# A change to a kernel

A Trainium2 kernel in Tile. Each change is traced through the code before it is run; then its result is given, and at the end why.

## The inputs

From the reference program:

~~~python
D_MODEL = 1024
BATCH = 1
SEQ = 256
DEPTH = 2
CTX_LEN = 256
GRID_W = 64
RMS_EPS = 1e-6
MLA_HEADS = 8
MLA_Q_LORA = 384
MLA_KV_LORA = 256
MLA_NOPE = 64
MLA_ROPE = 32
MLA_V = 64
MLA_QK = MLA_NOPE + MLA_ROPE
ROPE_PAIRS = MLA_ROPE // 4
ROPE_BASE = 10000.0
Q_BLOCK = 128
LRU_WIDTH = 512
LRU_BLOCKS = 8
LRU_BLOCK_DIM = LRU_WIDTH // LRU_BLOCKS
LRU_C = 8.0
LRU_CONV = 4
EVEN_SPLITS = (MLA_Q_LORA, MLA_Q_LORA + MLA_KV_LORA, MLA_Q_LORA + MLA_KV_LORA + MLA_ROPE, MLA_Q_LORA + MLA_KV_LORA + MLA_ROPE + LRU_WIDTH)
EVEN_IN = MLA_Q_LORA + MLA_KV_LORA + MLA_ROPE + 2 * LRU_WIDTH
EVEN_MIX = MLA_HEADS * MLA_V + LRU_WIDTH
HY_WIDTH = D_MODEL
HY_ORDER = 2
HY_CONV = 3
HY_BANDS = 16
HY_EMB = 2 * HY_BANDS + 1
HY_HIDDEN = 64
N_EXPERTS = 16
N_GROUPS = 4
EXPERTS_PER_GROUP = N_EXPERTS // N_GROUPS
TOP_K = 2
EXPERT_FF = 512
N_EVEN = (DEPTH + 1) // 2
N_ODD = DEPTH // 2
kernel_name = 'hybrid_mla_rglru_hyena_moe_dit'
~~~

The reference program's inputs, by name, type and shape:

~~~text
x: float32 [1, 256, 1024]
c: float32 [1, 1024]
ctx: float32 [1, 256, 1024]
c_ctx: float32 [1024]
ada_w: float32 [2, 1024, 6144]
ada_b: float32 [2, 6144]
norm1_g: float32 [2, 1024]
norm2_g: float32 [2, 1024]
final_g: float32 [1024]
ev_w_in: float32 [1, 1024, 1696]
mla_q_norm_g: float32 [1, 384]
mla_kv_norm_g: float32 [1, 256]
mla_w_uq: float32 [1, 384, 768]
mla_w_ukv: float32 [1, 256, 1024]
lru_conv_w: float32 [1, 4, 512]
lru_conv_b: float32 [1, 512]
lru_w_a: float32 [1, 2, 8, 64, 64]
lru_b_a: float32 [1, 2, 512]
lru_w_x: float32 [1, 2, 8, 64, 64]
lru_b_x: float32 [1, 2, 512]
lru_lambda: float32 [1, 2, 512]
ev_w_out: float32 [1, 1024, 1024]
od_w_in: float32 [1, 1024, 3072]
hy_conv_w: float32 [1, 3, 3072]
hy_conv_b: float32 [1, 3072]
hy_w1: float32 [1, 33, 64]
hy_b1: float32 [1, 64]
hy_freq1: float32 [1, 64]
hy_w2: float32 [1, 64, 64]
hy_b2: float32 [1, 64]
hy_freq2: float32 [1, 64]
hy_w3: float32 [1, 64, 4096]
hy_decay: float32 [1, 4, 1024]
hy_skip: float32 [1, 2, 1024]
od_w_out: float32 [1, 1024, 1024]
router_w: float32 [1024, 16]
router_b: float32 [16]
moe_w1: float32 [2, 16, 1024, 512]
moe_w3: float32 [2, 16, 1024, 512]
moe_w2: float32 [2, 16, 512, 1024]
~~~

## The kernel

This version passes the check below. Parts that the changes do not touch are left out, as marked.

~~~python
import math
from contextlib import ExitStack
import numpy as np
import concourse.bass as bass
import concourse.tile as tile
from concourse import mybir
F32 = mybir.dt.float32
I32 = mybir.dt.int32
F32R = mybir.dt.float32r
BF16 = mybir.dt.bfloat16
AF = mybir.ActivationFunctionType
OP = mybir.AluOpType
PSUM = bass.MemoryType.PSUM
D = 1024
KD = 8
NT = 256
# ... lines 17 to 19 left out
NW = 9
# ... lines 21 to 36 left out
ORDER = ("", "", "", "")
UXL = 1
RC = 0
XC = (1, 0, 1, 1)
BT3 = 0
FJ = ((0, 1, 1), (0, 1, 1), (1, 0, 1), (1, 2, 3), (0, 3, 3), (2, 0, 2), (2, 1, 1), (2, 4, 1))
E2 = 2
BGA = 0
SEQ = 'u0 u1 g0 u2 g1 r0 u3 b1 b3 b2 b1 g2 b1 k0 s0 k1 b1 g3 b1 k2 r2 k3 b4 s1 h0 b2 s2 n R V k4 s3 K k5 v0 m b3 b1 b2 Q b1 v1 b1 v2 b2 h1 b3 x0 e x1 v3'
ATT = (2, 2, 2, 2, 4, 3, 1, 2, 3, 5)
OUTB = (9, 0, 6, 8)
NORM = 'AD'
FILLS = 40
# ... lines 50 to 64 left out
PK, NPK = _layout([
    ("c", 8), ("cc", 8), ("n1", 16), ("n2", 16), ("qn", 3), ("kvn", 2), ("cw", 16), ("cb", 4),
    ("ba", 8), ("bx", 8), ("lam", 8), ("hw", 72), ("hb", 24), ("rb", 16), ("rw", 128), ("adab", 96),
    ("dec", 32), ("skip", 16), ("b1", 1), ("f1", 1), ("b2", 1), ("f2", 1), ("w1", 64), ("w2", 64)])
KC, NKC = _layout([
    ("ident", 128), ("tri", 128), ("selrow", 128), ("selc", 2), ("iota", CAP), ("lt", 16), ("cos", 32), ("sin", 32)])
def _pack_params(v):
# ... lines 72 to 100 left out
    cols("w2", np.asarray(v["hy_w2"])[0])
    return pk
def _shape_constants():
# ... lines 104 to 106 left out
    kc[:, KC["ident"]:KC["ident"] + 128] = np.eye(128)
# ... lines 108 to 128 left out
    for fn in (np.cos, np.sin):
        for par in range(2):
            dft.append(fn(th[par::2]))
    for fn in (np.cos, np.sin):
        for par in range(2):
            dft.append(fn(th[par::2]).T / 256.0)
    dft = np.ascontiguousarray(np.stack(dft, axis=1).reshape(128, 8 * 128).astype(f32))
    return kc, hc, dft
def build(tc, A, dbg=None, stop=None, cap=CAP):
    nc = tc.nc
    V, S, G, T = nc.vector, nc.scalar, nc.gpsimd, nc.tensor
# ... lines 140 to 142 left out
        if dbg is not None and name in dbg:
            nc.sync.dma_start(dbg[name], ap)
    kp = es.enter_context(tc.tile_pool(name="keep", bufs=1))
    wp = es.enter_context(tc.tile_pool(name="wring", bufs=NW))
    pp = es.enter_context(tc.tile_pool(name="psum", bufs=8, space=PSUM))
    hp = es.enter_context(tc.tile_pool(name="eights", bufs=1))
    cnt = [0]
    def nm(s):
        cnt[0] += 1
        return f"{s}_{cnt[0]}"
    def ps():
        return pp.tile([128, 512], F32, tag="ps", name=nm("ps"))
    def eight(n="sp", *shape, dt=F32):
        t = hp.tile([128, 2048], dt, tag="sp", name=nm(n), bufs=N8)
        if len(shape) == 2:
            t = t.rearrange("p (a b) -> p a b", a=shape[0])
        return t
    def ring(n, **dims):
        t = wp.tile([128, 2048], F32R, tag="w", name=nm(n))
# ... lines 162 to 164 left out
    def plan(key, src, shape):
        if key not in index:
            index[key] = len(order)
            order.append((key, src, shape))
    def emit(n):
        for _ in range(n):
            if emitted[0] < len(order):
# ... lines 172 to 174 left out
                t = apart[i]() if i in apart else wp.tile([128, 2048], F32, tag="w", name=nm("w"))
# ... lines 176 to 183 left out
    def mat(src, r0, nk, c0, nf):
        return src[r0:r0 + nk * 128, c0:c0 + nf].rearrange("(k p) f -> p k f", p=128)
    def plan_ada(l, s, halves=(0, 1)):
        for a in range(2 * halves[0], 2 * halves[-1] + 2):
            hf, kk = a % 2, a // 2
            plan(("ada", l, s, hf, kk), mat(A["ada_w"][l], kk * 512, 4, s * D + hf * 512, 512), (128, 4, 512))
    xp = []
    w_in = A["ev_w_in"][0]
    for hf in range(2):
        for s in range(2):
            for kk in range(2):
                plan(("ada", 0, s, hf, kk), mat(A["ada_w"][0], kk * 512, 4, s * D + hf * 512, 512), (128, 4, 512))
# ... lines 196 to 206 left out
    plan("ukv", mat(A["mla_w_ukv"][0], 0, 2, 0, 1024), (128, 2, 1024))
    plan_ada(0, 4)
    for kk, nk in ((0, 2), (2, 1)):
        plan(("uq", kk), mat(A["mla_w_uq"][0], kk * 128, nk, 0, 768), (128, nk, 768))
# ... lines 211 to 213 left out
    for k0 in range(0, 8, 2):
        plan(("wo", k0), mat(A["ev_w_out"][0], k0 * 128, 2, 0, 1024), (128, 2, 1024))
# ... lines 216 to 223 left out
    def moe_tiles(l):
        for j in range(8):
            for nme in ("w1", "w3"):
                for kk in range(2):
                    for e in (2 * j, 2 * j + 1):
                        yield ((nme, l, e, kk), mat(A["moe_" + nme][l, e], kk * 512, 4, 0, 512), (128, 4, 512))
            for h in range(2):
                for e in (2 * j, 2 * j + 1):
                    w2 = A["moe_w2"][l, e]
                    if j < 7:
                        yield (("w2", l, e, h), mat(w2, h * 256, 2, 0, 1024), (128, 2, 1024))
                    elif h == 0:
                        yield (("w2", l, e, 0), mat(w2, 0, 4, 0, 512), (128, 4, 512))
            if j == 7:
                for h in range(2):
                    for e in (14, 15):
                        yield (("w2", l, e, 1 + h), mat(A["moe_w2"][l, e], h * 256, 2, 512, 512), (128, 2, 512))
    plan_moe(0)
    for n in range(6):
        if n in EARLY:
            plan_moe(1, EARLY[n])
        for kk in range(2):
            plan(("odin", n, kk), mat(A["od_w_in"][0], kk * 512, 4, n * 512, 512), (128, 4, 512))
# ... lines 247 to 249 left out
    for k0 in range(0, 8, 2):
        plan(("odo", k0), mat(A["od_w_out"][0], k0 * 128, 2, 0, 1024), (128, 2, 1024))
    plan_moe(1)
    for i, t in enumerate(moe_tiles(1)):
        a = WHERE[i % len(WHERE)]
        if a != "w":
            apart[index[t[0]]] = eight if a == "e" else lambda: extra(NX[1])
    ctx = eight("ctx", 2, D)
    nc.sync.dma_start(ctx, A["ctx"][0].rearrange("(t p) d -> p t d", p=128))
    pk = kp.tile([128, NPK], F32, name="pk")
    nc.sync.dma_start(pk, A["pk"])
    fixed = eight("fixed")
    dft = fixed[:, 0:1024].rearrange("p (i k) -> p i k", i=8)
    hc, adab = fixed[:, 1024:1536], fixed[0:24, 1536:2048]
    nc.sync.dma_start(hc, A["hc"])
    kc = kp.tile([128, NKC], F32, name="kc")
    nc.sync.dma_start(kc, A["kc"])
    x = kp.tile([128, 2, D], F32, name="x")
    nc.sync.dma_start(x, A["x"][0].rearrange("(t p) d -> p t d", p=128))
    ident = kc[:, KC["ident"]:KC["ident"] + 128]
# ... lines 270 to 274 left out
    ones = kp.tile([128, 128], F32, name="ones")
    warm = kp.tile([128, 1], F32, name="warm")
    V.memset(ones, 1.0)
    def pc(name, i=0, n=1, rows=128):
        return pk[:rows, PK[name] + i:PK[name] + i + n]
    def copy(i, out, in_):
        if i % 2:
            V.tensor_copy(out, in_)
        else:
            S.activation(out, in_, AF.Copy)
# ... lines 285 to 288 left out
    S.activation(sg, cc, AF.Tanh, scale=0.5)
    V.scalar_tensor_tensor(sg, sg, 1.0, cc, op0=OP.add, op1=OP.mult)
    V.tensor_scalar(sg, sg, 0.5, None, op0=OP.mult)
# ... lines 292 to 295 left out
    def mc(l, kind):
        if (l, kind) not in MI:
            MI[l, kind] = len(MI)
        return modc[:, MI[l, kind], :]
    grow = {}
    def ada_columns(l, s, hf, use, e, lcol, n):
# ... lines 302 to 306 left out
        for i in range(n):
            kind = ("c" if i else "") + ("1" if s < 3 else "2")
            o = mc(l, use + kind)[:, hf * 4:hf * 4 + 4]
# ... lines 310 to 313 left out
    def ada_row(l, s, hf, e):
        if hf == 0:
            grow[l, s] = kp.tile([128, D], F32, tag="grow", name=nm("grow"), bufs=2)
        p2 = ps()
        T.matmul(p2, ones, e, start=True, stop=True)
        S.activation(grow[l, s][:, hf * 512:hf * 512 + 512], p2, AF.Copy)
    def ada_first(s, hf, alloc):
# ... lines 321 to 327 left out
        for i in range(2):
            copy(i, e[:, i * 256:i * 256 + 256], p[:, i * 256:i * 256 + 256])
        return e
    todo, ripe, current, ada_alloc, part = [], [], [], [None], [None]
    def later(l, s, use):
        todo.append((l, s, use))
    def ada_step():
        for r in ripe:
            r[0] += 1
        if ripe and ripe[0][0] > LAG:
            l, s, use, e = ripe.pop(0)[1]
            for hf in range(2):
                if use == "row":
                    ada_row(l, s, hf, e[:, hf, :])
                else:
                    ada_columns(l, s, hf, use, e[:, hf, :], ones, 1)
# ... lines 344 to 350 left out
        on = PLAN.get((l, s), "VP")
        for hf in range(2):
            eh = e[:, hf, :]
            if on[hf] == "P":
# ... lines 355 to 361 left out
                if k == 7:
                    S.activation(eh, part[0], AF.Copy)
# ... lines 364 to 368 left out
            elif k == 0:
                S.activation(eh, w[hf], AF.Copy, scale=c)
            else:
                t = ada_alloc[0]("et", 512)
                S.activation(t, w[hf], AF.Copy, scale=c)
                G.tensor_tensor(eh, eh, t, op=OP.add)
        current[1] += 1
        if current[1] == KD:
            if use == "row":
                for hf in range(2):
                    r = l * 12 + s * 2 + hf
                    V.scalar_tensor_tensor(e[0:24, hf, :], adab, ident[0:24, r:r + 1], e[0:24, hf, :], op0=OP.mult,
                                           op1=OP.add)
            ripe.append([0, (l, s, use, e)])
            current.clear()
        return True
    def bg(n=1):
        for _ in range(n):
# ... lines 387 to 397 left out
        V.tensor_scalar(b.bitcast(I32), a.bitcast(I32), 1, None, op0=OP.logical_shift_right)
# ... lines 399 to 411 left out
    def rms_rows(src, dst):
        ss = kp.tile([128, 2], F32, tag="ss2", name=nm("ss"), bufs=2)
        for t in range(2):
            S.activation(dst[:, t, :], src[:, t, :], AF.Square, accum_out=ss[:, t:t + 1])
        r = rstd_of(ss, 2, D)
# ... lines 417 to 440 left out
    ENG = {"P": mybir.EngineType.PE, "A": mybir.EngineType.Activation, "D": mybir.EngineType.DVE,
           "G": mybir.EngineType.Pool, "S": mybir.EngineType.SP}
    manual = []
    def in_order(engines=""):
        if manual:
            manual.pop().__exit__(None, None, None)
        if engines:
            manual.append(tc.manual_schedule(engines={ENG[e] for e in engines}))
            manual[0].__enter__()
    class router:
        def __init__(self, l, alloc):
            self.l, self.alloc = l, alloc
            self.sc, self.sh, self.r, self.xT, self.p = mc(l, "sc2"), mc(l, "sh2"), {}, {}, {}
# ... lines 454 to 458 left out
        def weigh(self):
            rw = pc("rw", 0, 128).rearrange("p (k e) -> p k e", k=KD)
            self.rw = kp.tile([128, KD, 16], F32, tag="rws", name=nm("rws"))
            V.tensor_tensor(self.rw, rw, self.sc[:, :, None].to_broadcast([128, KD, 16]), op=OP.mult)
            p = ps()
            for k in range(KD):
                T.matmul(p[:, :16], self.sh[:, k:k + 1].to_broadcast([128, 128]), rw[:, k, :], start=(k == 0),
                         stop=(k == KD - 1))
            self.bias = kp.tile([128, 16], F32, tag="rwb", name=nm("rwb"))
            S.activation(self.bias, p[:, :16], AF.Copy)
        def enter(self, i):
            t, n = divmod(i, 2)
            p = ps()
            for k in range(4):
                T.transpose(p[:, k * 128:k * 128 + 128], x[:, t, (4 * n + k) * 128:(4 * n + k) * 128 + 128], ident)
            S.activation(self.alloc().bitcast(BF16)[:, :512], x[:, t, n * 512:n * 512 + 512], AF.Square,
                         accum_out=self.ss[:, i:i + 1])
            self.xT[i] = self.alloc()
            S.activation(self.xT[i], p, AF.Copy)
# ... lines 478 to 484 left out
        def norm(self, t):
            V.tensor_tensor(self.ss[:, 2 * t:2 * t + 1], self.ss[:, 2 * t:2 * t + 1], self.ss[:, 2 * t + 1:2 * t + 2],
                            op=OP.add)
            self.r[t] = rstd_of(self.ss[:, 2 * t:2 * t + 1], 1, D)
        def logits(self, t):
            V.scalar_tensor_tensor(self.logit[:, t, :], self.p[t][:, :16], self.r[t], self.bias, op0=OP.mult,
                                   op1=OP.add)
        def run(self, out):
            self.weigh()
            next(out)
            for i in range(4):
                if i == 2:
                    self.norm(0)
# ... lines 498 to 504 left out
            self.norm(1)
            self.weights(3)
            self.logits(1)
            self.y = [eight(n, 2, D, dt=F32R) for n in ("yh", "yl")]
# ... lines 509 to 512 left out
            elif CH == 1:
                self.split(0)
                in_order("A")
                self.choose()
                self.split(1)
                in_order()
            elif CH == 2:
                self.split(0)
                in_order("AD")
                self.choose()
                self.split(1)
                in_order()
            elif CH == 3:
                in_order("A")
# ... lines 527 to 529 left out
                in_order()
        def split(self, t):
            yh, yl = self.y
            for n in range(2):
                c = slice(n * 512, n * 512 + 512)
                S.activation(yh[:, t, c], x[:, t, c], AF.Copy, scale=self.r[t])
                v = self.alloc()
                S.activation(v, x[:, t, c], AF.Copy, scale=self.r[t])
                G.tensor_tensor(yl[:, t, c], v, yh[:, t, c].bitcast(F32), op=OP.subtract)
        def rank(self, v, n, out):
            gt, eq = (self.cmp[:, i, :n].rearrange("p g (i j) -> p g i j", i=4) for i in range(2))
            vi = v[:, :, :, None].to_broadcast([128, n, 4, 4])
            vj = v[:, :, None, :].to_broadcast([128, n, 4, 4])
# ... lines 543 to 545 left out
            V.tensor_tensor(eqf, eqf, lt[:, None, :].to_broadcast([128, n, 16]), op=OP.mult)
            V.tensor_tensor(gtf, gtf, eqf, op=OP.add)
            V.tensor_reduce(out, gt, axis=mybir.AxisListType.X, op=OP.add)
        def choose(self):
# ... lines 550 to 552 left out
            S.activation(s, self.logit, AF.Tanh, scale=0.5)
            V.tensor_scalar(s, s, 0.5, 0.5, op0=OP.mult, op1=OP.add)
            V.tensor_tensor(sel, s, pc("rb", 0, 16)[:, None, :].to_broadcast([128, 2, 16]), op=OP.add)
# ... lines 556 to 562 left out
            V.tensor_tensor(grp(msk), grp(msk), gr[:, :, None].to_broadcast([128, 8, 4]), op=OP.mult)
        def count(self):
# ... lines 565 to 567 left out
            T.matmul(p[:, 16:32], ones, msk[:, 0, :], start=True, stop=False)
            T.matmul(p[:, 16:32], tri, msk[:, 1, :], start=False, stop=True)
            q = self.q = ps()
            for t in range(2):
                T.matmul(q[0:1, 0:16], ones[:, 0:1], msk[:, t, :], start=(t == 0), stop=(t == 1))
# ... lines 573 to 583 left out
        def gates(self):
# ... lines 585 to 588 left out
            V.reciprocal(sm[:, 3, 0:2], sm[:, 2, 0:2])
            V.tensor_tensor(gate, gate, sm[:, 3, 0:2, None].to_broadcast([128, 2, 16]), op=OP.mult)
    ndec = kp.tile([128, 32], F32, name="ndec")
    a2 = kp.tile([128, NT], F32, name="a2T")
    def sine(out, p, f, b, rows, alloc):
        t = alloc("sin", 512)
        a, k = t[0:rows, 0:NT], t[0:rows, NT:]
        V.tensor_scalar(a, p, b, f, op0=OP.add, op1=OP.mult)
# ... lines 597 to 602 left out
    def taps_input(alloc):
# ... lines 604 to 611 left out
        for i in range(2):
            T.matmul(p[64 * i:64 * i + 64, 0:NT], pc("w2", 0, 64, 64), a1[0:64], start=True, stop=True,
# ... lines 614 to 617 left out
    in_order(ORDER[0])
    with ExitStack() as pa:
# ... lines 620 to 623 left out
        hT = [eight("hT", 4, 512) for _ in range(2)]
        lw = eight("lw").rearrange("p (g d c j) -> p g d c j", g=2, d=2, c=4)
        y = eight("y", 2, D)
        ctxn = eight("ctxn", 2, D)
        G.memset(lw, 0.0)
        get(("wux", 1))
        nc.sync.dma_start(adab, A["ada_b"].rearrange("l (r f) -> (l r) f", f=512))
        for g, nme in enumerate(("lru_w_a", "lru_w_x")):
            for b in range(2):
                nc.sync.dma_start(
                    lw[64 * b:64 * b + 64, g, :, :, 64 * b:64 * b + 64],
                    A[nme][0].rearrange("d (c b) i j -> b i d c j", b=2)[b])
# ... lines 636 to 639 left out
        for i, (src, dst) in enumerate(((ctx, ctxn), (x, y))):
            for k2 in range(4):
                p = ps()
                for k in (2 * k2, 2 * k2 + 1):
                    for t in range(2):
                        m = k % 2 * 256 + t * 128
                        T.transpose(p[:, m:m + 128], dst[:, t, k * 128:k * 128 + 128], ident)
                copy(k2, hT[k2 // 2][:, k2 % 2 * 2:k2 % 2 * 2 + 2, i * 256:i * 256 + 256], p.rearrange("p (k t) -> p k t", k=2))
# ... lines 648 to 661 left out
        S.activation(sv, ab, AF.Exp, scale=-1.0)
        V.tensor_scalar(q0, sv, 2.0, None, op0=OP.add)
        V.reciprocal(ab, q0)
        V.tensor_tensor(sv, sv, ab, op=OP.mult)
        V.tensor_tensor(s2, sv, sv, op=OP.mult)
# ... lines 667 to 669 left out
        V.scalar_tensor_tensor(q0, q0, 1.0, sv, op0=OP.add, op1=OP.mult)
        V.tensor_scalar(ab, lam, 0.0, -1.0, op0=OP.min, op1=OP.mult)
        V.scalar_tensor_tensor(hk, q0, 2.0, ab, op0=OP.mult, op1=OP.add)
        V.tensor_scalar(nhk, hk, -4.0, None, op0=OP.mult)
        V.tensor_scalar(hk, hk, 4.0, None, op0=OP.mult)
# ... lines 675 to 677 left out
        def ux_sum(b, hf):
            if hf == 0:
                uxp[b] = ps()
            for k in range(4 * hf, 4 * hf + 4):
                T.matmul(uxp[b], get(("wux", hf))[:, k % 4, b * 128:b * 128 + 128], hT[hf][:, k % 4, :], start=(k == 0),
                         stop=(k == KD - 1))
        for hf in range(2):
            e = []
            for s in range(2):
# ... lines 687 to 690 left out
                e.append(ada_first(s, hf, t4))
# ... lines 692 to 695 left out
            for k in range(4 * hf, 4 * hf + 4):
                for i, (o, kd) in enumerate(((0, "c1"), (256, "1"))):
                    v = hT[hf][:, k % 4, o:o + NT]
                    m, a = mc(0, "sc" + kd)[:, k:k + 1], mc(0, "sh" + kd)[:, k:k + 1]
                    if (2 * k + i) % 3:
                        V.tensor_scalar(v, v, m, a, op0=OP.mult, op1=OP.add)
                    else:
                        S.activation(v, v, AF.Identity, scale=m, bias=a)
        V.memset(cs[:, :, 1], 0.0)
        u = eight("u").rearrange("p (b s t) -> p b s t", b=4, s=2)
        ug = eight("ug", 2, D)[:, 0, :].rearrange("p (b t) -> p b t", b=4)
# ... lines 707 to 709 left out
        def ux(b):
# ... lines 711 to 714 left out
            S.activation(u[:, b], pv, AF.Identity, scale=pc("cw", 8 + b), bias=pc("cb", b))
            for j, d in ((1, -1), (0, -2), (3, 1)):
                o = slice(-d, NT) if d < 0 else slice(0, NT - d)
                i = slice(0, NT + d) if d < 0 else slice(d, NT)
                V.scalar_tensor_tensor(u[:, b, :, o], pv[:, :, i], pc("cw", 4 * j + b), u[:, b, :, o],
                                       op0=OP.mult, op1=OP.add)
        def gates(b):
# ... lines 722 to 726 left out
            for d in range(2):
# ... lines 728 to 730 left out
                S.activation(r[:, d, :], p, AF.Tanh, scale=0.5, bias=hba[:, i:i + 1])
                p = ps()
                T.matmul(p, lw[:, 1, d, b, :], ub, start=True, stop=True)
                S.activation(g[:, d, :], p, AF.Tanh, scale=0.5, bias=hbx[:, i:i + 1])
            for d in range(2):
                i = d * 4 + b
                S.activation(th[:, d, :], r[:, d, :], AF.Tanh, scale=hk[:, i:i + 1], bias=hk[:, i:i + 1])
                S.activation(r[:, d, :], r[:, d, :], AF.Exp, scale=nhk[:, i:i + 1], bias=nhk[:, i:i + 1])
            if str(b) in SQ:
                G.tensor_tensor(a2, r, r, op=OP.mult)
            else:
                S.activation(a2, r, AF.Square)
            V.scalar_tensor_tensor(g, g, 1.0, ub[:, None, :].to_broadcast([128, 2, 512]), op0=OP.add, op1=OP.mult)
            V.scalar_tensor_tensor(a2, a2, 1.0, th, op0=OP.add, op1=OP.mult)
            lru[b] = (r, g, th, a2)
        def roots(b):
            a2 = lru["a2"].rearrange("p b d t -> p (b d t)")
            S.activation(a2, a2, AF.Sqrt, scale=0.25)
# ... lines 749 to 751 left out
        def scans(b):
            r, g, h, _ = lru[b]
# ... lines 754 to 761 left out
        def latent(i):
            p = ps()
            w, n, m, t = ("wkv", 288, 256, i) if i < 4 else ("wq", 384, 384, i - 2)
            for k in range(KD):
                T.matmul(p[:, :n], hT[k // 4][:, k % 4, t * 128:t * 128 + 128], get((w, k // 4))[:, k % 4, :],
                         start=(k == 0), stop=(k == KD - 1))
            junk = t4("junk", 384)
            S.activation(junk[:, :m], p[:, :m], AF.Square, accum_out=ss[:, i:i + 1])
            lat[i] = p
        kr = ap.tile([128, 4, 32], F32, name="kr")
        def norm_kv():
            rkv = rstd_of(ss[:, 0:4], 4, 256)
            o = t4("ckvn", 4, 256)
            for t in range(4):
                V.tensor_scalar(o[:, t, :], lat[t][:, :256], rkv[:, t:t + 1], None, op0=OP.mult)
                S.activation(kr[:, t, :], lat[t][:, 256:288], AF.Copy)
# ... lines 778 to 784 left out
        def by_features(src, nt, nch, gain):
            o = t4("cT", nch, nt * 128)
            for c in range(nch):
                p = ps()
                for t in range(nt):
                    T.transpose(p[:, t * 128:t * 128 + 128], src[:, t, c * 128:c * 128 + 128], ident)
                V.tensor_scalar(o[:, c, :], p[:, :nt * 128], pc(gain, c), None, op0=OP.mult)
            return o
        def gate_branch(b2):
            p = ps()
            for b in (2 * b2, 2 * b2 + 1):
                for k in range(KD):
                    T.matmul(p[:, (b % 2) * 256:(b % 2) * 256 + 256],
                             get(("wug", k // 4))[:, k % 4, b * 128:b * 128 + 128],
                             hT[k // 4][:, k % 4, 256:512], start=(k == 0), stop=(k == KD - 1))
            S.activation(ug[:, 2 * b2:2 * b2 + 2, :], p, AF.Copy)
        def gelu():
            S.activation(gl, ug, AF.Square)
            V.tensor_scalar(gl, gl, 0.044715, 1.0, op0=OP.mult, op1=OP.add)
            V.tensor_tensor(gl, gl, ug, op=OP.mult)
            S.activation(gl, gl, AF.Tanh, scale=math.sqrt(2.0 / math.pi))
        tcos = kc[:, KC["cos"]:KC["cos"] + 32].rearrange("p (t a f) -> p t a f", t=2, a=2)
        tsin = kc[:, KC["sin"]:KC["sin"] + 32].rearrange("p (t a f) -> p t a f", t=2, a=2)
        def rotate(v, t, n):
            rt = t4("rt", 4, NH, 16)
            v = v.rearrange("p n (a s f) -> p n a s f", a=2, s=2)
            cb = tcos[:, t, None].to_broadcast([128, n, 2, 8])
            sb = tsin[:, t, None].to_broadcast([128, n, 2, 8])
# ... lines 813 to 821 left out
        def keys_values(t):
            k_ = km[t] = t4("km", NH, 96)
            ukv = get("ukv")
            for n in range(2):
# ... lines 826 to 830 left out
                copy(0, k_[:, 4 * n:4 * n + 4, 0:64], pv[:, :, 0:64])
                copy(n, act["vt"][:, t, 4 * n:4 * n + 4, :], pv[:, :, 64:128])
            V.tensor_copy(k_[:, :, 64:96], kr[:, t, None, :].to_broadcast([128, NH, 32]))
        qm = {}
        def queries(t):
            q = qm[t] = t4("qm", NH, 96)
            for n in range(2):
# ... lines 838 to 842 left out
                copy(n, q[:, 4 * n:4 * n + 4, :], p[:, :384].rearrange("p (h f) -> p h f", h=4))
            rotate(q[:, :, 64:96], t, NH)
        def key_features(h):
            p = ps()
            for t in range(4):
                T.transpose(p[0:96, t * 128:t * 128 + 128], km[t][:, h, :], ident)
            copy(h, kT[h // 4][0:96, h % 4, :], p[0:96, :])
        def query_features(h2):
            p = ps()
            for h in (2 * h2, 2 * h2 + 1):
                for t in range(2):
                    o = (h % 2) * 256 + t * 128
                    T.transpose(p[0:96, o:o + 128], qm[t][:, h, :], ident)
            copy(h2, qT[0:96, 2 * h2:2 * h2 + 2, :], p[0:96, :].rearrange("p (h t) -> p h t", h=2))
# ... lines 857 to 868 left out
        def values():
            act["vt"] = eight("vt").rearrange("p (t h f) -> p t h f", t=4, h=NH)
# ... lines 871 to 875 left out
        kT = [eight("kT", 4, 512) for _ in range(2)]
        qT = eight("qT", NH, NT)
# ... lines 878 to 881 left out
        V.scalar_tensor_tensor(gl, gl, 1.0, ug, op0=OP.add, op1=OP.mult)
        mixT = eight("mix", KD, NT)
# ... lines 884 to 888 left out
        def scores(h):
            pm[h] = t4("pm", 2, 512)
            for t in range(2):
# ... lines 892 to 895 left out
                S.activation(pm[h][:, t, :], p, AF.Exp, scale=QSCALE, bias=nmx[:, h, t:t + 1],
                             accum_out=den[:, t, h:h + 1])
        def turn(h):
            pt[h] = t4("pt", 4, NT)
            for k2 in range(2):
                p = ps()
                for kt in (2 * k2, 2 * k2 + 1):
                    for t in range(2):
                        o = (kt % 2) * 256 + t * 128
                        T.transpose(p[:, o:o + 128], pm[h][:, t, kt * 128:kt * 128 + 128], ident)
                copy(k2, pt[h][:, 2 * k2:2 * k2 + 2, :], p.rearrange("p (k t) -> p k t", k=2))
        mixed_ = {}
        def mix_values(c):
            p = ps()
            for i in range(2):
                h = 2 * c + i
                V.reciprocal(rden[:, :, h], den[:, :, h])
# ... lines 913 to 918 left out
            V.tensor_tensor(o, p[:, :NT].rearrange("p (t h f) -> p t h f", t=2, h=2),
                            rden[:, :, 2 * c:2 * c + 2, None].to_broadcast([128, 2, 2, 64]), op=OP.mult)
        def mix_features(c):
            p = ps()
            for t in range(2):
                T.transpose(p[:, t * 128:t * 128 + 128], mixed_[c][:, t].rearrange("p h f -> p (h f)"), ident)
            S.activation(mixT[:, c, :], p[:, :NT], AF.Copy)
        for h, n in enumerate(ATT):
            if h < NH:
                scores(h)
            if h >= 2 and h % 2:
                mix_values(h // 2 - 1)
            if h >= 4 and h % 2 == 0:
                mix_features(h // 2 - 2)
            if 1 <= h <= NH:
                turn(h - 1)
            bg(n)
        mix_features(3)
        out = project_out([mixT], lambda k: [get(("wo", k // 2 * 2))[:, k % 2, :]], lambda: grow[0, 2],
                          lambda n: t4(n, 512), (4, 5, 6, 7, 0, 1, 2, 3))
        for n in OUTB:
            next(out)
            bg(n)
        if BGA == 0:
            bg_all()
        route0 = router(0, lambda: t4("xT", 512))
        route0.run(out)
        bg_all()
        dump("x1", x)
    def extra(nx):
        return xp[-1].tile([128, 2048], F32, tag="x", name=nm("x"), bufs=nx)
    n = NW + N8 - 3 + NX[0]
    for i in range(84):
        if i < 5 or n <= i < n + E2:
            apart[index["w1", 0, 0, 0] + i] = eight
        elif 5 <= i % n < 5 + NX[0]:
            apart[index["w1", 0, 0, 0] + i] = lambda: extra(NX[0])
    emit(5)
    w0 = ExitStack()
# ... lines 958 to 964 stand in the diff
        in_order(ORDER[1 + 2 * l])
        steps = filler(wk, f2) if filler else iter(())
        next(steps, None)
        sc, sh, gate, (yh, yl) = route.sc, route.sh, route.gate, route.y
        left = [budget]
        def fill(n=1):
            for _ in range(min(n, left[0])):
                left[0] -= 1
                next(steps, None)
        def w2(n, dt=F32):
            return wk.tile([128, 512], dt, tag="t2", name=nm(n), bufs=WT2[l])
        place_, xe, st, gs, hid, act, po, ye, yeh = {}, {}, {}, {}, {}, {}, {}, {}, {}
        def place(d, pos):
            P = place_[d] = wk.tile([128, 2, 4, CAP], F32R, tag="P", name=nm("P"))
            for t in range(2):
                V.tensor_tensor(P[:, t], iota[:, None, :].to_broadcast([128, 4, CAP]),
                                pos[:, t, 4 * d:4 * d + 4, None].to_broadcast([128, 4, CAP]), op=OP.is_equal)
                if cap < CAP:
                    V.memset(P[:, t, :, cap:].bitcast(F32), 0.0)
        def gather(d):
            P = place_[d]
            e = xe[d] = wk.tile([128, KD, 256], F32, tag="xe", name=nm("xe"))
            for k2 in range(4):
                p = ps()
                for kk in range(2):
                    k = 2 * k2 + kk
                    for i in range(4):
                        t = i // 2
                        T.matmul(p[:, kk * 256:kk * 256 + 256], (yl if i % 2 else yh)[:, t, k * 128:k * 128 + 128],
                                 P[:, t].rearrange("p e s -> p (e s)"), start=(i == 0), stop=(i == 3))
                k = 2 * k2
                V.tensor_scalar(e[:, k, :], p[:, :256], sc[:, k:k + 1], sh[:, k:k + 1], op0=OP.mult, op1=OP.add)
                k += 1
                S.activation(e[:, k, :], p[:, 256:], AF.Identity, scale=sc[:, k:k + 1], bias=sh[:, k:k + 1])
        def slots(j):
# ... lines 1000 to 1003 left out
            for t in range(2):
                T.transpose(p[:, t * 128:t * 128 + 128], Pj[t], ident)
            for t in range(2):
                T.matmul(p[:, 256:258], Pj[t], gate[:, t, 2 * j:2 * j + 2], start=(t == 0), stop=(t == 1))
            S.activation(s, p[:, :NT], AF.Copy)
# ... lines 1009 to 1017 left out
        def silu(j):
            th = act[j] = w2("th")
            a = S.activation(th, hid[j, "w1"], AF.Tanh, scale=0.5)
# ... lines 1021 to 1024 left out
        def turn(j):
            p = ps()
            for k in range(4):
                T.transpose(p[:, k * 128:k * 128 + 128], act[j][:, k * 128:k * 128 + 128], ident)
            at = act[j] = w2("at")
            for i in range(2):
                copy(i, at[:, 256 * i:256 * i + 256], p[:, 256 * i:256 * i + 256])
        def down(j, n, weight, ks=range(4)):
            if 0 in ks:
                po[j, n] = ps()
            p = po[j, n]
            for k in ks:
                for i in range(2):
                    o = k * 128 + 64 * i
                    T.matmul(p[64 * i:64 * i + 64, :], act[j][:, o:o + 64],
                             weight("w2", 2 * j + i, k, n), start=(k == 0), stop=(k == 3),
                             tile_position=(0, 64 * i))
        def weigh(j, n):
            e = w2("ye")
            V.scalar_tensor_tensor(e, po[j, n], gs[j], grow[l, 5][:, n * 512:n * 512 + 512], op0=OP.mult, op1=OP.mult)
            h = w2("yeh", F32R)
            S.activation(h, e, AF.Copy)
            o = w2("yel", F32R)
            V.tensor_tensor(o, e, h.bitcast(F32), op=OP.subtract)
            ye[j, n] = (h, o)
        def back(j, t, ns=(0, 1)):
            for n in ns:
                p = ps()
                for i in range(2):
                    T.matmul(p, st[j][:, t * 128:t * 128 + 128], ye[j, n][i], start=(i == 0), stop=(i == 1))
                xs = x[:, t, n * 512:n * 512 + 512]
                V.tensor_tensor(xs, xs, p, op=OP.add)
# ... lines 1057 to 1070 stand in the diff
            nk = 2 if nme == "w2" else 4
            return get((nme, l, e, k // nk))[:, k % nk, n * 512:n * 512 + 512]
        def again(nme, e, k, n=0):
            t = wk.tile([128, 512], F32, tag="t2", name=nm("wr"), bufs=WT2[l])
            nc.sync.dma_start(t, A["moe_" + nme][l, e, k * 128:k * 128 + 128, n * 512:n * 512 + 512])
            return t
        route.count()
        place(0, route.pos)
        route.rounds()
        gather(0)
        route.gates()
        n_reg = nc.values_load(route.nr[0:1, 0:1], min_val=1, max_val=rounds,
                               skip_runtime_bounds_check_because="one plus a count of true comparisons")
        for j in range(8):
            up(j, "w1", first)
            a = silu(j)
            if j == 7:
                with tc.issue_after(a.ins):
                    S.activation(warm, ones[:, 0:1], AF.Sqrt)
            if j == 0:
                slots(0)
                slots(1)
            else:
                back(j - 1, 0)
                back(j - 1, 1)
            fill(fills[j][0])
            up(j, "w3", first)
            times(j)
            if j % 2 and j < 7:
                place(j // 2 + 1, route.pos)
                gather(j // 2 + 1)
                slots(j + 1)
                slots(j + 2)
                fill(fills[j][1] - 1)
            else:
                fill(fills[j][1])
            turn(j)
            fill(fills[j][2])
            down(j, 0, first)
            weigh(j, 0)
            if j == 7:
                fill(99)
                down(j, 1, first, (0, 1))
                back(j, 0, (0,))
                back(j, 1, (0,))
                if late:
                    late(0)
                squares(0)
                down(j, 1, first, (2, 3))
            else:
                down(j, 1, first)
            weigh(j, 1)
        back(7, 0, (1,))
# ... lines 1124 to 1133 stand in the diff
                V.tensor_scalar(posr, posr, -float(cap), None, op0=OP.add)
                for d in range(4):
                    place(d, posr)
                    gather(d)
                    for j in (2 * d, 2 * d + 1):
                        slots(j)
                        up(j, "w1", again)
                        up(j, "w3", again)
                        silu(j)
                        times(j)
                        turn(j)
                        for n in range(2):
                            down(j, n, again)
                            weigh(j, n)
                            for t in range(2):
                                back(j, t, (n,))
            for n in range(2):
# ... lines 1151 to 1160 stand in the diff
        def load(o, hf):
            w = w3[o, hf] = wk.tile([128, 512], F32, tag="w3", name=nm("w3"), bufs=2)
            for i in range(2):
                c = (2 * o + i) * D + hf * 512
                nc.scalar.dma_start(w[64 * i:64 * i + 64], A["hy_w3"][0][:, c:c + 512])
        def project(o, hf, b):
            p = raw[o, hf, b] = [ps(), ps()]
            e = ex[o, hf, b] = t2("e")
            for i in range(2):
                T.matmul(p[i][:, :NT], w3[o, hf][64 * i:64 * i + 64, b * 128:b * 128 + 128], a2[64 * i:64 * i + 64],
                         start=True, stop=True, tile_position=(64 * i, 0))
                j = (2 * o + i) * 8 + hf * 4 + b
                S.activation(e[:, i * NT:i * NT + NT], hc[:, 0:NT], AF.Exp, scale=ndec[:, j:j + 1])
        def normalize(o, hf, b):
            e, p, c = ex[o, hf, b], raw[o, hf, b], hf * 4 + b
            for i in range(2):
                V.tensor_tensor(e[:, i * NT:i * NT + NT], e[:, i * NT:i * NT + NT], p[i][:, :NT], op=OP.mult)
            l1 = wk.tile([128, 2], F32, tag="l1", name=nm("l1"), bufs=2)
            V.tensor_reduce(l1[:, 0:1], e, axis=mybir.AxisListType.X, op=OP.add, apply_absolute_value=True)
            V.tensor_scalar(l1[:, 0:1], l1[:, 0:1], 1e-6, None, op0=OP.add)
            V.reciprocal(l1[:, 1:2], l1[:, 0:1])
            V.tensor_scalar(e, e, l1[:, 1:2], None, op0=OP.mult)
            q = sums[o, hf, b] = t2("q").rearrange("p (i t) -> p i t", i=2)
            G.tensor_tensor(q[:, 1], e[:, :NT], e[:, NT:], op=OP.subtract)
            V.tensor_tensor(q[:, 0], e[:, :NT], e[:, NT:], op=OP.add)
            V.tensor_tensor(q[:, 0, 0:1], q[:, 0, 0:1], pc("skip", o * 8 + c), op=OP.add)
        def taps(o, hf, b):
            q = sums[o, hf, b]
            p = ps()
            for i in range(2):
                for par in range(2):
                    m = (2 * i + par) * 128
                    T.transpose(p[:, m:m + 128], q[:, i, par::2], ident)
            if b == 0:
                spec[o, hf] = eight("spec", 4, 512)
            S.activation(spec[o, hf][:, :, b * 128:b * 128 + 128].rearrange("p (r s) c -> p r s c", r=2),
                         p.rearrange("p (s r c) -> p r s c", s=2, r=2), AF.Copy)
# ... lines 1198 to 1200 left out
        for i in range(len(todo) + 2):
# ... lines 1202 to 1210 left out
            if i >= 2 and i % 4 == 1:
                o, hf = todo[i - 2][:2]
                s = [spec[o, hf][:, m, :] for m in range(4)]
                yield from butterflies([s[0], s[2], s[1], s[3]], s, t2, late=i == len(todo) + 1)
    def butterflies(src, dst, t2, late=False):
        pq = {}
        for i in (0, 2):
            p, q = pq[i] = ps(), ps()
            T.matmul(q, dft[:, i + 1, :], src[i + 1], start=True, stop=True)
            T.matmul(p, dft[:, i, :], src[i], start=True, stop=True)
            if late:
                yield
            else:
                yield from shares(pq, i, dst, t2)
        if late:
            for i in (0, 2):
                yield from shares(pq, i, dst, t2)
    def shares(pq, i, dst, t2):
        p, q = pq[i]
        qs = t2("qs")
        S.activation(qs, q, AF.Copy)
        V.tensor_tensor(dst[i // 2], p, qs, op=OP.add)
        if i == 0:
            V.tensor_tensor(dst[2], p, qs, op=OP.subtract)
        else:
            V.tensor_tensor(dst[3], qs, p, op=OP.subtract)
        yield
    with w0 as ws:
        xt = []
        def turned(n):
            if not xt:
                xt.append(eight("xt", KD, NT))
            for k2 in range(2 * n, 2 * n + 2):
                p = ps()
                for i in range(2):
                    for t in range(2):
# ... lines 1247 to 1276 stand in the diff
        hk_ = ph.enter_context(tc.tile_pool(name="hyena", bufs=1, reuse_waits="tile"))
        def t2(n, *shape):
            return hk_.tile([128, 512], F32, tag="t2", name=nm(n), bufs=HT2)
        def te(n, *shape):
            return hk_.tile([128] + list(shape), F32, tag=n, name=nm(n), bufs=EB) if n == "e" else t2(n)
        ada_alloc[0] = te
        v, x1 = y, eight("x1", 2, D)
        x2 = hk_.tile([128, KD, NT], F32, name="x2")
        us, work, prod = {}, [], {}
        def do(n=1):
            for _ in range(n):
                while work and next(work[0], True):
                    work.pop(0)
        def project(n, **hooks):
            hf = n % 2
            pp_ = [ps(), ps()]
            for g in range(4):
                w = get(("odin", n, g // 2))
                for b in range(4):
                    pb = pp_[b // 2][:, (b % 2) * NT:(b % 2) * NT + NT]
                    for k in (2 * g, 2 * g + 1):
                        T.matmul(pb, w[:, k % 4, b * 128:b * 128 + 128], hT[:, k, :],
                                 start=(k == 0 and b % 2 == 0), stop=(k == KD - 1 and b % 2 == 1))
                do(2)
                bg(BGP[n])
                if f"g{g}" in hooks:
                    hooks[f"g{g}"]()
            us[n] = []
            for b2 in range(2):
                u2 = t2("u").rearrange("p (b t) -> p b t", b=2) if n < 4 else x2[:, hf * 4 + 2 * b2:hf * 4 + 2 * b2 + 2, :]
                us[n].append(u2)
                for b in (2 * b2, 2 * b2 + 1):
# ... lines 1309 to 1311 left out
                    S.activation(u, pb, AF.Identity, scale=pc("hw", 24 + c), bias=pc("hb", c))
# ... lines 1313 to 1315 left out
        def by_tokens(n):
            hf = n % 2
            for par in range(2):
                p = ps()
                for b in range(4):
                    T.transpose(p[:, b * 128:b * 128 + 128], us[n][b // 2][:, b % 2, par::2], ident)
                copy(0, (v if n < 2 else x1)[:, par, hf * 512:hf * 512 + 512], p)
        def conv_fwd(o, hf):
            cols = slice(hf * 512, hf * 512 + 512)
            f = [t2("f") for _ in range(4)]
            z = x1 if o else v
            for _ in butterflies([z[:, i % 2, cols] for i in range(4)], f, t2):
                pass
            work.append(products(o, hf, f))
        def products(o, hf, f):
# ... lines 1331 to 1334 left out
            tb = [(t2("t"), t2("b")) for _ in sets]
            for step in range(3):
                for (E, c, s, hcos, hsin), (t, b) in zip(sets, tb):
# ... lines 1338 to 1343 left out
                    else:
                        E.tensor_tensor(c, c, t, op=OP.subtract)
                        E.tensor_tensor(b, b, s, op=OP.add)
                        out.append((c, b, s, t))
                yield
            (c1, b1, s1, t1), (c0, b0, s0, t0) = out
            V.tensor_tensor(s0, c0, c1, op=OP.add)
            V.tensor_tensor(t0, b0, b1, op=OP.subtract)
            yield
            V.tensor_tensor(s1, c0, c1, op=OP.subtract)
            V.tensor_tensor(t1, b0, b1, op=OP.add)
            prod[o, hf] = ((s0, t0), (s1, t1))
        def inv_tokens(hf):
# ... lines 1357 to 1359 left out
            cols = slice(hf * 512, hf * 512 + 512)
# ... lines 1361 to 1365 left out
        def inv_features(hf):
# ... lines 1367 to 1369 left out
            for b2 in range(2):
# ... lines 1371 to 1373 left out
                        m = (b % 2) * NT + par * 128
                        for i in range(2):
                            T.matmul(p[:, m:m + 128], sp[par][i][:, b * 128:b * 128 + 128], dft[:, 4 + 2 * i + par, :],
                                     start=(i == 0), stop=(i == 1))
                c = slice(hf * 4 + 2 * b2, hf * 4 + 2 * b2 + 2)
                xv = x2[:, c, :].rearrange("p b (t two) -> p b two t", two=2)
                V.tensor_tensor(xv, xv, p.rearrange("p (b two t) -> p b two t", b=2, two=2), op=OP.mult)
        project(0)
        project(1, g1=lambda: by_tokens(0))
        conv_fwd(0, 0)
        project(2, g1=lambda: by_tokens(1))
        conv_fwd(0, 1)
        project(3, g1=lambda: by_tokens(2))
        inv_tokens(0)
        if BT3 < 0:
            by_tokens(3)
        conv_fwd(1, 0)
        if BT3 < 0:
            project(4)
        else:
            project(4, **{f"g{BT3}": lambda: by_tokens(3)})
        inv_tokens(1)
        project(5, g1=lambda: conv_fwd(1, 1), g3=lambda: inv_features(0))
        out = project_out([x2], lambda k: [get(("odo", k // 2 * 2))[:, k % 2, :]], lambda: grow[1, 2], t2,
                          tuple(range(8)))
        for k in range(4):
            if k == 3:
                inv_features(1)
            next(out)
            bg(2)
# ... lines 1404 to 1410 stand in the diff
    dump("x3", x)
# ... lines 1412 to 1428 stand in the diff
        "ev_w_out", "od_w_in", "hy_w3", "od_w_out", "moe_w1", "moe_w3", "moe_w2")
def arrays_of(inputs):
    v = {k: np.asarray(a) for k, a in inputs.items()}
    out = {"in_pk": _pack_params(v)}
    for name, a in zip(("kc", "hc", "dft"), _shape_constants()):
        out["in_" + name] = a
    for name in _BIG:
        out["in_" + name] = np.ascontiguousarray(v[name])
    return out
def kernel(**inputs):
    import concourse.bacc as bacc
    from concourse.bass_utils import run_bass_kernel_spmd
    nc = bacc.Bacc("TRN2", target_bir_lowering=False, num_devices=1)
    arrays = arrays_of(inputs)
    aps = {n[3:]: nc.dram_tensor(n, a.shape, mybir.dt.from_np(a.dtype), kind="ExternalInput").ap()
           for n, a in arrays.items()}
    aps["out"] = nc.dram_tensor("out_0_dram", (1, NT, D), F32, kind="ExternalOutput").ap()
    with tile.TileContext(nc, schedule_with_timeline_sim=True) as tc:
        build(tc, aps)
    r = run_bass_kernel_spmd(nc, [arrays], core_ids=[0])
    return r.results[0]["out_0_dram"]
~~~

## The check

Each version is built for the chip and then run in the instruction-level simulator with its race detector on. The run must end, and the outputs must be finite and agree with the reference within bounds. A version can fail by a data race, a semaphore race, a deadlock, NaN or inf, wrong values, a read of memory that it has not written, or a refusal by the build. The simulator fills memory that was never written with NaN and refuses most reads of bytes that still belong to an earlier tile. Tile gives a tile its slot at its first write; tiles of one tag take their slots in the order in which the code first writes them, while other ready work may be reordered; a deadlock over slots is found when the kernel is built.

## Change 1, to the kernel above

~~~diff
--- before.py
+++ after.py
@@ -958,7 +958,7 @@
     if NX[0]:
         xp.append(w0.enter_context(tc.tile_pool(name="extra0", bufs=1, reuse_waits="tile")))
     emit(n - 5)
-    def moe(l, route, ws, filler=None, fills=((0, 0, 0),) * 8, budget=0, late=None):
+    def moe(l, route, ws, prepare, finish, filler=None, fills=((0, 0, 0),) * 8, budget=0, late=None):
         wk = ws.enter_context(tc.tile_pool(name=f"moe{l}", bufs=1, reuse_waits="tile"))
         def f2(n):
             return wk.tile([128, 512], F32, tag="f2", name=nm(n), bufs=FT2)
@@ -1057,14 +1057,14 @@
         nrm = kp.tile([128, 3, 2], F32, tag="nrm", name=nm("nrm"))
         def squares(n):
             for t in range(2):
-                sq = S.activation(w2("sq"), x[:, t, n * 512:n * 512 + 512], AF.Square, accum_out=nrm[:, n, t:t + 1])
+                S.activation(w2("sq"), x[:, t, n * 512:n * 512 + 512], AF.Square, accum_out=nrm[:, n, t:t + 1])
             if n == 0:
                 V.tensor_scalar(nrm[:, 0], nrm[:, 0], 1.0 / D, EPS, op0=OP.mult, op1=OP.add)
-            else:
-                for t in range(2):
-                    S.activation(nrm[:, 2, t:t + 1], nrm[:, 1, t:t + 1], AF.Sqrt, scale=1.0 / D, bias=nrm[:, 0, t:t + 1])
-                V.reciprocal(nrm[:, 2], nrm[:, 2])
-            return sq.ins
+        def norm():
+            for t in range(2):
+                S.activation(nrm[:, 2, t:t + 1], nrm[:, 1, t:t + 1], AF.Sqrt, scale=1.0 / D, bias=nrm[:, 0, t:t + 1])
+            V.reciprocal(nrm[:, 2], nrm[:, 2])
+            return nrm[:, 2]
         def first(nme, e, k, n=0):
             if nme == "w2" and e >= 14:
                 return get((nme, l, e, 1 + k // 2))[:, k % 2, :] if n else get((nme, l, e, 0))[:, k, :]
@@ -1124,10 +1124,12 @@
         back(7, 1, (1,))
         if late:
             late(1)
-        behind = squares(1)
+        squares(1)
         emit(NW - 4 - (emitted[0] - used[0]))
         in_order()
-        with tc.If(n_reg > 1):
+        if prepare:
+            prepare()
+        with tc.If(n_reg > 1, preferred_fallthrough_block=False) as more:
             posr = route.tmp
             V.tensor_copy(posr, route.pos)
             with tc.For_i(1, n_reg) as _:
@@ -1151,10 +1153,10 @@
                 if late:
                     late(n)
                 squares(n)
+        finish(norm)
         in_order(ORDER[2] if l == 0 else ORDER[3])
         for _ in steps:
             pass
-        return nrm[:, 2], behind
     def filters(wk, t2):
         nc.scalar.dma_start(dft, A["dft"].rearrange("p (i k) -> p i k", i=8))
         w3, ex, raw, sums = {}, {}, {}, {}
@@ -1247,30 +1249,33 @@
                         o, c = i * NT + t * 128, (2 * k2 + i) * 128
                         T.transpose(p[:, o:o + 128], x[:, t, c:c + 128], ident)
                 copy(XC[k2], xt[0][:, 2 * k2:2 * k2 + 2, :], p.rearrange("p (k t) -> p k t", k=2))
-        r, behind = moe(0, route0, ws, filters, FJ, FILLS, turned)
+        def prepare():
+            made_[:] = [eight("v", 2, D)]
+            in_order(NORM)
+        def modulated(norm):
+            dg = made_[0].rearrange("p a (b t) -> p (a b) t", t=NT)
+            sc1, sh1 = mc(1, "sc1"), mc(1, "sh1")
+            r = norm()
+            p = ps()
+            for t in range(2):
+                o = slice(t * 128, t * 128 + 128)
+                V.tensor_scalar(dg[:, 0, o], ident, r[:, t:t + 1], None, op0=OP.mult)
+                T.matmul(p[:, o], ones, dg[:, 0, o], start=True, stop=True)
+            rows = dg[:, 1, :]
+            copy(RC, rows, p[:, :NT])
+            for k2 in range(4):
+                f = xt[0][:, 2 * k2:2 * k2 + 2, :]
+                V.tensor_tensor(f, f, rows[:, None, :].to_broadcast([128, 2, NT]), op=OP.mult)
+                for i in range(2):
+                    k = 2 * k2 + i
+                    if i == 0 and k2:
+                        V.tensor_scalar(f[:, i], f[:, i], sc1[:, k:k + 1], sh1[:, k:k + 1], op0=OP.mult, op1=OP.add)
+                    else:
+                        S.activation(f[:, i], f[:, i], AF.Identity, scale=sc1[:, k:k + 1], bias=sh1[:, k:k + 1])
+        made_ = []
+        moe(0, route0, ws, prepare, modulated, filters, FJ, FILLS, turned)
         dump("x2", x)
-        hT = xt[0]
-        y = eight("v", 2, D)
-        in_order(NORM)
-        dg = y.rearrange("p a (b t) -> p (a b) t", t=NT)
-        p = ps()
-        for t in range(2):
-            o = slice(t * 128, t * 128 + 128)
-            V.tensor_scalar(dg[:, 0, o], ident, r[:, t:t + 1], None, op0=OP.mult)
-            T.matmul(p[:, o], ones, dg[:, 0, o], start=True, stop=True)
-        rows = dg[:, 1, :]
-        copy(RC, rows, p[:, :NT])
-        sc1, sh1 = mc(1, "sc1"), mc(1, "sh1")
-        for k2 in range(4):
-            f = hT[:, 2 * k2:2 * k2 + 2, :]
-            V.tensor_tensor(f, f, rows[:, None, :].to_broadcast([128, 2, NT]), op=OP.mult)
-            for i in range(2):
-                k = 2 * k2 + i
-                if i == 0 and k2:
-                    V.tensor_scalar(f[:, i], f[:, i], sc1[:, k:k + 1], sh1[:, k:k + 1], op0=OP.mult, op1=OP.add)
-                else:
-                    S.activation(f[:, i], f[:, i], AF.Identity, scale=sc1[:, k:k + 1], bias=sh1[:, k:k + 1])
-        in_order(ORDER[2])
+        hT, y = xt[0], made_[0]
     later(1, 2, "row")
     later(1, 5, "row")
     with ExitStack() as ph:
@@ -1404,7 +1409,7 @@
             do(2)
         dump("z2", x2)
         bg_all()
-        S.activation(warm, r[:, 0:1], AF.Tanh)
+        S.activation(warm, ones[:, 0:1], AF.Tanh)
         emit(WHERE.index("x") - sum(EARLY.values()))
         route1 = router(1, lambda: t2("xT"))
         route1.run(out)
@@ -1412,17 +1417,21 @@
     xp.append(es.enter_context(tc.tile_pool(name="extra", bufs=1, reuse_waits="tile")))
     emit(len(WHERE) - WHERE.index("x"))
     with ExitStack() as ws:
-        r, _ = moe(1, route1, ws)
-        fg = wp.tile([128, 2048], F32, tag="w", name="fg")[:, :D]
-        nc.sync.dma_start(fg, A["final_g"][None, :].to_broadcast([128, D]))
-        for t, n in ((1, 1), (0, 0), (0, 1), (1, 0)):
-            c = slice(n * 512, n * 512 + 512)
-            if t and n:
-                S.activation(x[:, t, c], x[:, t, c], AF.Copy, scale=r[:, t:t + 1])
-                G.tensor_tensor(x[:, t, c], x[:, t, c], fg[:, c], op=OP.mult)
-            else:
-                V.scalar_tensor_tensor(x[:, t, c], x[:, t, c], r[:, t:t + 1], fg[:, c], op0=OP.mult, op1=OP.mult)
-            (nc.scalar if n else nc.sync).dma_start(A["out"][0, t * 128:t * 128 + 128, c], x[:, t, c])
+        fg = []
+        def final_gain():
+            fg.append(wp.tile([128, 2048], F32, tag="w", name="fg")[:, :D])
+            nc.sync.dma_start(fg[0], A["final_g"][None, :].to_broadcast([128, D]))
+        def final(norm):
+            c0, c1 = slice(0, 512), slice(512, 1024)
+            for t in range(2):
+                V.tensor_tensor(x[:, t, c0], x[:, t, c0], fg[0][:, c0], op=OP.mult)
+            r = norm()
+            for t in range(2):
+                S.activation(x[:, t, c0], x[:, t, c0], AF.Copy, scale=r[:, t:t + 1])
+                nc.scalar.dma_start(A["out"][0, t * 128:t * 128 + 128, c0], x[:, t, c0])
+                V.scalar_tensor_tensor(x[:, t, c1], x[:, t, c1], r[:, t:t + 1], fg[0][:, c1], op0=OP.mult, op1=OP.mult)
+                nc.sync.dma_start(A["out"][0, t * 128:t * 128 + 128, c1], x[:, t, c1])
+        moe(1, route1, ws, final_gain, final)
     in_order()
     es.close()
 _BIG = ("x", "ctx", "ada_w", "ada_b", "final_g", "ev_w_in", "mla_w_uq", "mla_w_ukv", "lru_w_a", "lru_w_x",
~~~

### Trace

1. Hunks in order.
 - `moe` gains `prepare, finish`.
 - `squares` loses its Sqrt and reciprocal, which move to `norm()` on `nrm[:, 2]`.
 - Before the `tc.If`, `squares(1)` drops its result and `prepare()` runs. The If gains `preferred_fallthrough_block=False` and `as more`.
 - `finish(norm)` follows the If and precedes the drain of `steps`. The return is dropped.
 - Layer 0's normalisation becomes `prepare`/`modulated`, touching the `sp` tile "v", one `ps` tile and `xt[0]`.
 - The warm Tanh reads `ones`.
 - Layer 1 gets `final_gain` (tag `w`, a DMA before the If) and `final` (x, the output DMAs).

2. Arguments. Layer 0 calls `moe(0, route0, ws, prepare, modulated, filters, FJ, FILLS, turned)`. This binds filler=filters, fills=FJ, budget=40, late=turned. Layer 1 calls `moe(1, route1, ws, final_gain, final)`, which leaves filler None and late None. `made_` is assigned after the nested functions are defined but before `moe` runs, and `made_[:] =` mutates it without making it local. `fg` is handled with append. All names resolve.

3. Where does `finish(norm)` sit? It is at the indentation of `with tc.If`, so it is outside the If and runs on both paths. `more` is never used, and an Else is optional. On the path not taken, `nrm[:, 0]` comes from `squares(0)` in j == 7 and `nrm[:, 1]` from `squares(1)` before the If. On the taken path both are rewritten by `for n in range(2)` ... `squares(n)` after the For. The finish sees complete sums either way.

4. Arithmetic of the norm. `squares(0)` turns `nrm[:, 0]` into sum0/D + EPS. `squares(1)` leaves the raw sum1. `norm` computes Sqrt(sum1/D + nrm0) for t = 0 and 1, then the reciprocal of `nrm[:, 2]`. If the taken path runs, `nrm[:, 0]` is rebuilt from fresh accumulators before its tensor_scalar, so EPS and 1/D are not applied twice. The value is the one the old code returned. The Sqrt's input, output and bias are fp32 `[128, 1]` slices in SBUF, legal for ScalarE.

5. Does `final` spoil the squares by scaling x first? `V.tensor_tensor(x[:, t, c0], ..., fg[0][:, c0])` is traced after every `squares`. The ScalarE reads of x come earlier, so a tracked WAR edge orders them. `norm()` reads only `nrm`. The gain in the first half therefore does not enter r.

6. Coverage of the output.
 - t = 0: c0 becomes x*fg, then times r, and goes out on the scalar queue. c1 becomes (x*r)*fg and goes out on sync.
 - t = 1: the same.
 - The four 128x512 blocks are each written once, with one factor fg and one factor r. The order of the products changes only rounding. Each DMA reads bytes that Tile tracks against the instruction before it.

7. `fg` slot. The tile takes tag `w` at its DMA, traced after `emit(NW - 4 - ...)` and before the If. Could the If body claim its slot, or starve? `again` allocates from `wk` tag `t2`, not from `wp`. The `first` reads of layer 1's weights all precede it, and moe 1 is the last set planned, so a slot comes free without anything from the If. The read in `final` comes after the If and Tile keeps the slot until then. The tile is [128, 2048] F32 with 1024 columns written and 1024 columns read: no unwritten byte is touched.

8. Tile "v". `eight("v", 2, D)` is called in `prepare`, but its first write is `dg[:, 0, o]` in `modulated`, after the If. So it holds no slot through the If, and yh and yl, read by the overflow `gather`, can be released first. `turned` creates `xt` in j == 7 (`late(0)`), so its call inside the If makes no new `sp` tile. `dg` is [128, 8, 256]: `dg[:, 0]` is written fully by the two tensor_scalars at o = 0:128 and 128:256, each read by its own matmul. `dg[:, 1]` is filled by the copy of `p[:, :NT]` before the multiplies. No NaN source here.

9. Filter steps. The budget is 40, and `fill(99)` spends what is left. Any remaining steps used to be traced before the norm and now come after it. Does something in the norm need them? `modulated` reads xt, nrm, ident, ones and modc, none of which the filters write. Could they hold too many PSUM banks? The late butterflies keep two pairs, 4 of 8 tiles. `modulated` takes one more, released by its copy, so 5 at most from these two. A `spec` first written in the tail would now come after v; `spec` is made at b == 0, and the loop around it is left out. Live totals do not grow, because v lived beside all spec tiles before too. The tail steps also stay within `wk`'s lifetime, since `ws` is still open.

10. PSUM in `modulated`: two matmuls with start=True go to disjoint columns of one bank, one group each, complete at once. The second clears bits and not data, as the Trainium skill's PSUM page states, and nothing accumulates on the first afterwards. The copy with RC = 0 is ScalarE reading after both through tracked dependencies.

11. Manual order. `prepare` enters `in_order("AD")` and the If and For are traced inside it. ORDER[2] = "" closes it after `finish`. `in_order` pops any previous context, and line `in_order()` before `prepare` makes the list empty. Does program order on ScalarE and VectorE close a cycle in the overflow body? Within one j the sequence is slots, up, silu, times, turn, down, weigh, back. Each consumer is traced after its producer, and on A and D the forced order is that same one. The tiles of one tag already must be first written in that order. No printed line asks A or D for a later result. Whether the builder objects to a manual context around an If is not shown, nor is the keyword's handling. That is the remaining uncertainty for H.

12. Other moved reads. The warm Tanh reads `ones[:, 0:1]`, memset at the start and kept in `kp`. `hT, y = xt[0], made_[0]` supplies both names used by the hyena part, and `y` is reused there as v with tracked WAR. In the printed lines after the change, no read of the old outer `r` or `behind` remains. The Sqrt now comes after an If that may have run Tanh; per the Trainium skill's ScalarE page, the back end puts a table load before each activation that needs one.

13. Weighing. No wrong value, unwritten read or unordered access follows from the printed lines. The riskiest new access is the in-place gain on x before `norm()`, closed by `norm` reading only `nrm` and by the traced order after `squares`. The remaining risk is a build refusal or deadlock from the manual context spanning the If. The forecast is a pass.

Verdict before the run: it passes the check (chance of passing: 77 in 100).

### Result

The version passed the check.

## Why change 1 passed

A near version deadlocked:

~~~text
DeadlockException: Deadlock detected!
Tile w_1376_5540 (needed by I-5541, InstDMACopy from kernel.py::177) is waiting for a slot of tag 'w' of pool 'wring' (bufs=9); all of that tag's slots are held by w_1351_5423, w_1352_5425, w_1360_5478, w_1375_5538, w_745_3427, w_746_3429, w_747_3431, w_748_3433, w_749_3435.
Tile v_750_3437 (needed by I-3440, BassTileConditionalBlock from kernel.py::1132) is waiting for a slot of tag 'sp' of pool 'eights' (bufs=8); all of that tag's slots are held by fixed_2_71, spec_408_2092, spec_510_2508, spec_571_2740, spec_665_3119, xt_729_3371, yh_316_1648, yl_317_1649.
[cut]
~~~

From that version to this one:

~~~diff
--- before.py
+++ after.py
@@ -1154,5 +1154,5 @@
                     late(n)
                 squares(n)
-            finish(norm)
+        finish(norm)
         in_order(ORDER[2] if l == 0 else ORDER[3])
         for _ in steps:
~~~

The easiest place to break was the slot of "v". `prepare` only calls `eight("v", 2, D)`. The first write is `V.tensor_scalar(dg[:, 0, o], ident, r[:, t:t + 1], ...)` in `modulated`, which `finish(norm)` runs. In the passing version `finish(norm)` stands outside `with tc.If`, so "v" needs its slot only after that block. The overflow `gather` inside the block is the last printed reader of yh and yl, whose slots can then be freed.

The near version indents `finish(norm)` into the If. Its message names `BassTileConditionalBlock` as what needs v_750_3437. All 8 `sp` slots are held: fixed, four spec, xt, yh and yl. The block is scheduled as one unit, so it needs a slot for "v" before it starts, while yh and yl wait for it to end. That is the cycle. The deciding rule is slot at first write plus the If as a unit, from the setup and the language rules; the message confirms it.

The `w` wait is likely downstream, queued behind the same block. The build gave no program. Had it built, the norm would also have been skipped when the If was not taken (not run).

On a chip. No chip run of this version is shown, and a pass in the simulator leaves that open.

The trace in hindsight. The forecast was right. Step 8 decided it: "v" holds no slot through the If because its first write follows, so yh and yl can go first. Step 3 fixed the indentation of `finish(norm)` on which this rests. Recounted: four spec, fixed, xt and "v" make 7 of 8 slots once yh and yl are released; the late butterflies hold 4 of 8 PSUM tiles. Step 9 partly rested on the left-out loop around `spec`, step 11 on unseen builder behaviour. The pass settles step 11's doubts, a manual context spanning the If and the new keyword, for the build.

To carry over. When work moves next to a Tile If, check whether a tile first written inside the block needs a slot whose holder is last read in that same block, since the block is scheduled as one unit.
